# A change to a kernel

A Trainium2 kernel in Tile. Each change is traced through the code before it is run; then its result is given, and at the end why.

## The inputs

From the reference program:

~~~python
D_MODEL = 1024
BATCH = 1
SEQ = 256
DEPTH = 2
MLA_HEADS = 8
MLA_NOPE = 64
MLA_ROPE = 32
MLA_QK = MLA_NOPE + MLA_ROPE
MLA_V = 64
MLA_Q_RANK = 384
MLA_KV_RANK = 256
ROPE_BASE = 10000.0
Q_BLOCK = 128
GLA_HEADS = 4
GLA_DK = 64
GLA_DV = 128
GLA_GATE_RANK = 16
GLA_TAU = 16.0
GLA_CHUNK = 64
S5_CH = 512
S5_GROUP = 16
S5_GROUPS = S5_CH // S5_GROUP
S5_STATE = 64
S5_DT_MIN = 0.001
S5_DT_MAX = 0.1
N_BRANCH = 3
BRANCH_W = 512
D_FF = 4 * D_MODEL
EPS = 1e-6
IN_SIZES = (MLA_Q_RANK, MLA_KV_RANK, MLA_ROPE,
            GLA_HEADS * GLA_DK, GLA_HEADS * GLA_DK, GLA_HEADS * GLA_DV, GLA_GATE_RANK, GLA_HEADS * GLA_DV,
            S5_CH,
            N_BRANCH * D_MODEL)
D_IN = sum(IN_SIZES)
DEPTH_2 = 1
HEAD_DIM = 64
HEADS_PER_GROUP = 8
DILATED_GROUPS = ((128, 1), (512, 4), (2048, 16))
N_GROUPS = len(DILATED_GROUPS)
N_ATTN_HEADS = N_GROUPS * HEADS_PER_GROUP
ATTN_W = N_ATTN_HEADS * HEAD_DIM
ATTN_OUT_W = HEADS_PER_GROUP * HEAD_DIM
BLOCK = 128
RMS_EPS = 1e-6
def setup_inputs(seed=0):
    out = dict(first_inputs(seed))
    for name, value in second_inputs(seed + 1).items():
        if name != "x":
            out[name + "_2"] = value
    return out
def setup_inputs(seed=0):
    import zlib
    import numpy as np
    out = dict(_drawn_inputs(seed))
    spreads = {}
    factors = {'mla_q_norm_g': 8.0,
     'mla_kv_norm_g': 8.0,
     'mla_q_head_g': 8.0,
     'mla_k_head_g': 8.0,
     'gla_b_gate': 2.752,
     'gla_out_g': 5.876,
     's5_lam_re': 64.0,
     's5_b_re': 3.423,
     's5_b_im': 3.375,
     's5_c_re': 3.444,
     's5_c_im': 3.448,
     's5_b_glu': 48.772,
     'gate_b': 8.0,
     'rel_bias_table_2': 8.005,
     'b_glu_2': 18.075,
     'b_dw_2': 9.731,
     'b_conv_ln_2': 18.719,
     'b_conv_out_2': 12.407,
     'g_post_ffn_2': 8.524,
     'g_pre_mix_2': 6.216,
     'g_conv_ln_2': 6.663,
     'g_post_mix_2': 7.252}
    for name, (base, spread) in spreads.items():
        noise = np.random.default_rng([zlib.crc32(name.encode()), seed]).standard_normal(out[name].shape)
        drawn = base * np.exp(spread * noise) if base else spread * noise
        out[name] = __import__('jax').numpy.asarray(drawn.astype(out[name].dtype))
    for name, factor in factors.items():
        out[name] = (out[name] * factor).astype(out[name].dtype)
    return out
~~~

## The kernel

This version passes the check below. Parts that the changes do not touch are left out, as marked.

~~~python
import math
from contextlib import ExitStack
import numpy as np
import concourse.bass as bass
import concourse.tile as tile
from concourse import mybir
from concourse._compat import with_exitstack
F32 = mybir.dt.float32
F32R = mybir.dt.float32r
U32 = mybir.dt.uint32
AF = mybir.ActivationFunctionType
OP = mybir.AluOpType
AX = mybir.AxisListType
P = 128
S = 256
D = 1024
EPS = 1e-6
NEG = -1e30
BIG = 3.0e38
PI = math.pi
# ... lines 21 to 24 left out
TWO_PI_LO = 2.0 * math.pi - 6.28125
GELU_C = math.sqrt(2.0 / math.pi)
# ... lines 27 to 34 left out
def _pp_cols():
    cols, n = {}, 0
    for l in range(2):
        for name, w in _PP1:
            cols[name, l] = (n, n + w)
            n += w
    for name, w in _PP2:
        cols[name] = (n, n + w)
        n += w
    return cols, n
PP_COLS, PP_N = _pp_cols()
_CST = [("ident", 128), ("ones", 128), ("cmask", 256), ("gmask", 128), ("reset", 256), ("iota", 64),
        ("cos", 32), ("sin", 32)]
CST_COLS = {}
# ... lines 49 to 53 left out
def f_blocks(w, l, c0, nk, n=1):
    return [(w, l, k, c0 + P * j, c0 + P * (j + 1)) for j in range(n) for k in range(nk)]
def t_blocks(w, l, ks, c0, c1):
    return [(w, l, k, c0, c1) for k in ks]
# ... lines 58 to 60 left out
        out += [("w_in", l, k, C_GLR, C_GLR + 16), (None, 16), ("w_in", l, k, C_KPE, C_KPE + 32)]
    return out
def blk_w(b):
    return b[1] if b[0] is None else b[4] - b[3]
class Plan:
# ... lines 66 to 71 stand in the diff
        self.items.append((blocks, fn))
    def do(self, fn):
        self.items.append((None, fn))
    def step(self, gen, n=1, pri=0):
# ... lines 76 to 88 left out
    def units(self):
        return [b for b, _ in self.items if b is not None]
# ... lines 91 to 104 left out
def make(k, tc, ins, out, dbg=None):
    nc = tc.nc
    plan = Plan()
    k.nc, k.tc = nc, tc
# ... lines 109 to 116 stand in the diff
    def mm_f(ps, H, L, aH, aL, nk, off=0, m=P):
        for i in range(nk):
            w = slice((off + i) * m, (off + i + 1) * m)
            nc.tensor.matmul(ps, H[:, w], aH[:, i, :], start=(i == 0), stop=False)
            nc.tensor.matmul(ps, H[:, w], aL[:, i, :], start=False, stop=False)
            nc.tensor.matmul(ps, L[:, w], aH[:, i, :], start=False, stop=(i == nk - 1))
    def mm_t(ps, aH, aL, ki, t, H, L, cols, start, stop):
# ... lines 124 to 130 stand in the diff
        o = sm(n, f"rsq{n}") if out is None else out
        nc.gpsimd.tensor_tensor(o, m, k.mhalf[:, 0:1].to_broadcast([P, n]), op=OP.pow)
        return o
    def mm_tile():
        return k.ps_mm.tile([P, 512], F32, tag="mm", name="mm")
    def acc_tile():
        return k.ps_acc.tile([P, 512], F32, tag="acc", name="acc")
# ... lines 138 to 141 left out
    def t2(name="t2", shape=(P, 512), dt=F32):
        return k.main.tile(list(shape), dt, tag="t2", name=name)
    def t1(name="t1", shape=(P, 256), dt=F32):
        return k.main.tile(list(shape), dt, tag="t1", name=name)
    def behind(first, second):
        tc.add_manual_dep(second.ins, first.ins.name,
                          mybir.DependencyInfo(mybir.DependencyClass.Sync, mybir.DependencyReason.DATA))
    def dump(name, ap):
        if dbg is not None and name in dbg:
            nc.sync.dma_start(dbg[name], ap)
    def dump_x(name):
        if dbg is not None and name in dbg:
            for t in range(2):
                nc.sync.dma_start(dbg[name][:, t, :], k.xt[t])
    k.__dict__.update(split=split, mm_f=mm_f, mm_t=mm_t, sm=sm, rsq=rsq, mm_tile=mm_tile,
                      behind=behind, acc_tile=acc_tile, tr_tile=tr_tile, t4=t4, t2=t2, t1=t1, dump=dump, dump_x=dump_x)
    return plan
def norm_rs(k, ss, eps=EPS * D):
    m = k.sm(1, "nm")
    k.nc.vector.tensor_scalar(m, ss[:, 0:1], ss[:, 1:2], eps, op0=OP.add, op1=OP.add)
    return k.rsq(m, 1)
def transpose_half(k, t, q, src, g, dst):
    nc = k.nc
    ts = slice(t * P, (t + 1) * P)
    ps = {"m": k.mm_tile, "a": k.acc_tile, "t": k.tr_tile}[NT[2 * t + q]]()
    for j in range(4):
        c = q * 4 + j
# ... lines 169 to 175 stand in the diff
def sumsq(k, src_half, ss, h):
    junk = k.nrm.tile([P, 512], F32, tag="junk", name="junk")
    k.nc.scalar.activation(junk, src_half, AF.Square, accum_out=ss[:, h:h + 1])
def raw_pair(k):
# ... lines 180 to 182 left out
def pair_of(h):
    return lambda c: (h[0], h[1], c)
def x_half(t, h, k):
    return k.xt[t][:, h * 512:(h + 1) * 512]
def residual_raw(k, t, accs, scale, g, dst):
    nc = k.nc
    with k.tc.high_priority(PRI_N):
        for h in range(2):
            xs = x_half(t, h, k)
            if scale is None:
# ... lines 193 to 195 left out
            transpose_half(k, t, h, k.xt[t], g, dst)
def token_ss(k, t):
    ss = k.sm(2, f"ss{t}")
    for h in range(2):
        sumsq(k, x_half(t, h, k), ss, h)
    return ss
def norm_full(k, t, rsn, ss, gb, dst):
    nc = k.nc
    rs = norm_rs(k, ss)
    nc.vector.tensor_scalar(rsn[:, t:t + 1], rs, math.sqrt(D), None, op0=OP.mult)
    xn = k.nrm.tile([P, D], F32, tag="xn", name="xn")
    nc.vector.scalar_tensor_tensor(xn, k.xt[t], rsn[:, t:t + 1], gb, op0=OP.mult, op1=OP.mult)
    for q in range(2):
        transpose_half(k, t, q, xn, None, dst)
def row_tile(k, i, name):
    gb = k.t4(name)
    k.nc.sync.dma_start(gb, k.ins["rows"][i:i + 1, :].partition_broadcast(P))
    return gb
def post_residual(k, t, accs, gb, eps=EPS * D):
    nc = k.nc
    ss = k.sm(2, "ssp")
# ... lines 217 to 220 left out
    sumsq(k, accs[0], ss, 0)
    scaled(0)
    sumsq(k, accs[1], ss, 1)
    rs = norm_rs(k, ss, eps)
    scaled(1)
    for h in range(2):
        xs = x_half(t, h, k)
        nc.vector.scalar_tensor_tensor(xs, ag[h], rs, xs, op0=OP.mult, op1=OP.add)
        yield h, slice(h * 512, (h + 1) * 512), xs
def spill_x(k, t):
    k.nc.sync.dma_start(k.xd[t], k.xt[t])
def full_norm(k, st, row, h):
    gb = row_tile(k, row, "gnorm")
    st.rsn = k.small.tile([P, 2], F32, tag="rsn", name="rsn")
    for t in range(2):
        norm_full(k, t, st.rsn, token_ss(k, t), gb, pair_of(h))
    st.hrs = k.small.tile([P, 2], F32, tag="hrs", name="hrs")
    k.nc.vector.tensor_scalar(st.hrs, st.rsn, 0.5, None, op0=OP.mult)
def load_x(k, src):
    k.xt = []
    for t in range(2):
        x = k.t4(f"x{t}")
        k.nc.sync.dma_start(x, src[t])
        k.xt.append(x)
def new_h(k):
    hH = k.act.tile([P, 8, S], F32R, tag="hH", name="hH")
    hL = k.act.tile([P, 8, S], F32R, tag="hL", name="hL")
    return hH, hL
def s5_setup(k, l, st):
    nc = k.nc
    pp = k.pp
    sp = k.s5p
    lre, lim, ldt = pp("lre", l), pp("lim", l), pp("ldt", l)
    def v(name):
        return sp.tile([P, 16], F32, tag=name, name=name)
    def raw(name, i):
        t = k.t2(name, (P, 32, 16))
        nc.sync.dma_start(t.rearrange("p a i -> p (a i)"), k.ins["s5p"][l, :, i * 512:(i + 1) * 512])
        return t
    st.c, st.cs = raw("s5c", 2), raw("s5cs", 3)
    b, bs = raw("s5b", 0), raw("s5bs", 1)
# ... lines 262 to 272 left out
    st.f, st.r, st.ET, st.F = f, r, {}, {}
# ... lines 274 to 308 left out
    st.EL = sp.tile([P, 2, 4, 16, 2], F32, tag="EL", name="EL")
    for c in range(2):
        nc.scalar.activation(st.EL[:, 0, :, :, c], LR, AF.Copy)
        nc.scalar.activation(st.EL[:, 1, :, :, c], LI, AF.Copy, scale=(-1.0, 1.0)[c])
    for x, c in ((st.c, 1), (st.cs, 0)):
        xv = x.rearrange("p (j c) i -> p c j i", c=2)[:, c]
        nc.scalar.activation(xv, xv, AF.Copy, scale=-1.0)
    st.b, st.bs = b, bs
# ... lines 317 to 321 left out
    for c in range(2):
        nc.scalar.activation(bs.rearrange("p (j c) i -> p c j i", c=2)[:, c],
                             b.rearrange("p (j c) i -> p c j i", c=2)[:, 1 - c], AF.Copy)
# ... lines 325 to 336 left out
def s5_expand(k, dst, src):
    for g in range(2):
        rows, cols = slice(64 * g, 64 * g + 64), slice(16 * g, 16 * g + 16)
# ... lines 340 to 355 left out
        ps = pts[hq]
# ... lines 357 to 360 left out
    st.F[ct] = s5_powers(k, st, "s5f", 4, st.c, st.cs, ct, OP.subtract)
# ... lines 362 to 364 left out
    ps = k.tr_tile()
# ... lines 366 to 398 left out
    st.Sn = k.t4("Sn", (P, 16, 64))
    nc.scalar.activation(st.Sn, rm, AF.Sin, scale=-TWO_PI_DN)
    nc.scalar.activation(ph, rm, AF.Sin, scale=PI)
    nc.scalar.activation(ph, ph, AF.Square)
    nc.scalar.activation(ph, ph, AF.Copy, scale=-2.0, bias=1.0)
    st.C = ph
    nc.vector.tensor_tensor(rm, bcm(k.reset[:, 0:64], 16), bcl(r4, 64), op=OP.mult)
    st.D = rm
# ... lines 407 to 410 left out
    ps = k.tr_tile()
# ... lines 412 to 417 left out
    ps = k.acc_tile()
# ... lines 419 to 447 left out
    ps = k.acc_tile()
# ... lines 449 to 470 left out
    st.y = k.t4("s5y", (P, 4, S))
# ... lines 472 to 484 left out
    st.g2 = k.t4("s5g2", (P, 4, S))
    nc.vector.scalar_tensor_tensor(st.g2, w, 1.0, y, op0=OP.add, op1=OP.mult)
    st.gH = k.t4("s5gH", (P, 4, S), F32R)
    st.gL = k.t4("s5gL", (P, 4, S), F32R)
    k.split(st.gH, st.gL, st.g2, 0.5)
    st.oH = k.t4("s5oH", (P, 4, S), F32R)
    st.oL = k.t4("s5oL", (P, 4, S), F32R)
def s5_glu_tile(k, l, st, n, H, L, off):
    nc = k.nc
    ps = k.mm_tile()
# ... lines 495 to 500 left out
def gla(k, l, st):
    nc = k.nc
    pp = k.pp
    bg = pp("bgate", l)
    ps = k.acc_tile()
# ... lines 506 to 534 left out
    ps = k.tr_tile()
    for tt in range(2):
# ... lines 537 to 542 left out
        ps = k.acc_tile()
        psv = ps.rearrange("p (a b c) -> p a b c", a=2, b=2)
        rows = slice(64 * par, 64 * par + 64)
        for tt in range(2):
# ... lines 547 to 549 left out
        for tt in range(2):
# ... lines 551 to 572 left out
    st.goH = k.t4("goH", (P, 4, S), F32R)
    st.goL = k.t4("goL", (P, 4, S), F32R)
# ... lines 575 to 581 left out
        for tt, T, half in todo:
# ... lines 583 to 586 left out
        for tt, T, half in todo:
# ... lines 588 to 592 left out
    for tt in range(2):
        ss = k.sm(4, "gss")
# ... lines 595 to 614 left out
    ps = k.tr_tile()
# ... lines 616 to 623 left out
    st.rs = k.small.tile([P, 4], F32, tag="mla_rs", name="mla_rs")
    k.rsq(m, 4, st.rs)
    st.rs2 = k.small.tile([P, 4], F32, tag="mla_rs2", name="mla_rs2")
# ... lines 627 to 629 left out
    ps = k.tr_tile()
# ... lines 631 to 634 left out
    st.ssk = k.sm(2, "ssk")
# ... lines 636 to 638 left out
    st.kr = k.small.tile([P, 2, 32], F32, tag="kr", name="kr", bufs=1)
# ... lines 640 to 646 left out
def rope_tables(k, l, st):
    nc = k.nc
    st.gA, st.gB = [], []
    cos, sin = k.cos.rearrange("p (t c) -> p t c", t=2), k.sin.rearrange("p (t c) -> p t c", t=2)
    for i, nm in enumerate(("qrow", "krow")):
        g = k.pp(nm, l)
        gA = k.small.tile([P, 2, 32], F32, tag=f"gA{i}", name=f"gA{i}", bufs=1)
        gB = k.small.tile([P, 2, 32], F32, tag=f"gB{i}", name=f"gB{i}", bufs=1)
# ... lines 655 to 661 left out
def mla_q_evac(k, l, st, t, ps):
# ... lines 663 to 666 left out
    ss = k.sm(4, "qss")
    nc.vector.tensor_reduce(ss, sq, axis=AX.X, op=OP.add)
    nc.vector.tensor_scalar(ss, ss, st.rs2[:, t:t + 1], 1.0 / 96, op0=OP.mult, op1=OP.mult)
    nc.vector.tensor_scalar(ss, ss, EPS, None, op0=OP.add)
    rh = k.rsq(ss, 4)
# ... lines 672 to 674 left out
    ra = k.small.tile([P, 4, 32], F32, tag="ropea", name="ropea", bufs=1)
    rb = k.small.tile([P, 4, 32], F32, tag="ropeb", name="ropeb")
    gA, gB = st.gA[0][:, t], st.gB[0][:, t]
    nc.vector.tensor_tensor(ra, qn[:, :, 64:96], bcm(gA, 4), op=OP.mult)
    nc.vector.tensor_tensor(rb[:, :, 0:16], qn[:, :, 80:96], bcm(gB[:, 0:16], 4), op=OP.mult)
    nc.vector.tensor_tensor(rb[:, :, 16:32], qn[:, :, 64:80], bcm(gB[:, 16:32], 4), op=OP.mult)
    nc.vector.tensor_add(qn[:, :, 64:96], ra, rb)
    return qn
def mla_kv_evac(k, l, st, t, ps, v):
# ... lines 684 to 687 left out
    ss = k.sm(4, "kss")
    nc.vector.tensor_reduce(ss, sq, axis=AX.X, op=OP.add)
    nc.vector.tensor_scalar(ss, ss, st.rs2[:, 2 + t:3 + t], st.ssk[:, t:t + 1], op0=OP.mult, op1=OP.add)
    nc.vector.tensor_scalar(ss, ss, 1.0 / 96, EPS, op0=OP.mult, op1=OP.add)
    rh = k.rsq(ss, 4)
# ... lines 693 to 696 left out
    st.made = nc.vector.tensor_tensor(kn[:, :, 64:96], bcm(st.kr[:, t], 4), bcl(rh, 32), op=OP.mult)
    nc.scalar.activation(v, psv[:, :, 64:128], AF.Copy, scale=st.rs[:, 2 + t:3 + t])
    return kn
def mla_attn(k, l, st, hf):
# ... lines 701 to 706 left out
    def turn_qk(pr):
        pts = [k.tr_tile(), k.acc_tile()]
        for ps, src in zip(pts, (st.qn[hf], st.kn[hf])):
            for hh in hs:
                for t in range(2):
                    k.behind(made, nc.tensor.transpose(ps[0:96, (2 * hh + t) * P:(2 * hh + t + 1) * P],
                                                       src[t][:, 2 * pr + hh, :], k.ident))
        qk[pr] = []
        for ps, g in zip(pts, ("qhg", "khg")):
            dst = k.t2("mla_T", (P, 2, S))
            nc.scalar.activation(dst[0:96].rearrange("p a b -> p (a b)"), ps[0:96], AF.Copy,
                                 scale=k.pp(g, l)[0:96, :])
            qk[pr].append(dst)
    def scores(pr):
        qT, kT = qk.pop(pr)
        pss = [k.acc_tile() for _ in hs]
# ... lines 723 to 742 left out
    def turn_p(pr):
        pts = [k.tr_tile(), k.acc_tile()]
# ... lines 745 to 749 left out
        for hh in hs:
            pTs[pr].append(k.t2("mla_pT"))
            last[pr] = nc.scalar.activation(pTs[pr][hh][:, 0:384], pts[hh][:, 0:384], AF.Copy)
    def values(pr):
        pos[pr] = k.acc_tile()
# ... lines 755 to 759 left out
    def evac(pr):
        k.split(st.moH[:, 2 * hf + pr], st.moL[:, 2 * hf + pr], pos[pr][:, 0:S])
# ... lines 762 to 775 left out
    evac(0)
# ... lines 777 to 783 left out
    evac(1)
    yield
class TAcc:
    def __init__(self, k, n, hold=None):
        self.k, self.n, self.hold = k, n, HOLD if hold is None else hold
        self.accs = [[k.acc_tile() for _ in range(2)] for _ in range(2)]
        self.held = []
    def mm(self, u, t, aH, aL, ki, H, L, hs=(0, 1)):
        for h in hs:
            self.k.mm_t(self.accs[t][h], aH, aL, ki, t, H, L, slice(h * 512, (h + 1) * 512),
                        u == 0, u == self.n - 1)
    def unit(self, u, aH, aL, ki, H, L):
        self.mm(u, 0, aH, aL, ki, H, L)
        if u < self.n - self.hold:
            self.mm(u, 1, aH, aL, ki, H, L)
        else:
            self.held.append((u, 1, aH, aL, ki, H, L))
    def finish(self):
        for h in range(2):
# ... lines 803 to 809 stand in the diff
        def run(H, L):
            if u == 0:
                box["ps"] = [k.acc_tile(), k.acc_tile()]
            for j in range(2):
                aH, aL, i = src()(2 * u + j)
                k.mm_t(box["ps"][0], aH, aL, i, 0, H, L, slice(512 * j, 512 * j + 512),
                       u == 0 and j == 0, u == 3 and j == 1)
            held.append((u, H, L))
            if u == 3:
                evac(0, box["ps"][0])
                for uu, HH, LL in held:
                    for j in range(2):
                        aH, aL, i = src()(2 * uu + j)
                        k.mm_t(box["ps"][1], aH, aL, i, 1, HH, LL, slice(512 * j, 512 * j + 512),
                               uu == 0 and j == 0, uu == 3 and j == 1)
                evac(1, box["ps"][1])
        return run
# ... lines 827 to 834 stand in the diff
        H, L = k.t4("fH4", (P, 4, S), F32R), k.t4("fL4", (P, 4, S), F32R)
        for n in range(4):
            hid[n] = (H[:, n:n + 1], L[:, n:n + 1])
        hid["4"] = H, L
    H, L = hid["4"]
    ts = slice(t * P, (t + 1) * P)
    ps = k.tr_tile()
# ... lines 842 to 847 stand in the diff
        k.mm_f(ps[:, :S], H, L, st.hH, st.hL, nk)
        with k.tc.high_priority(PRI_E):
            evac(ps)
    plan.unit(blocks, run)
def plan_layer(k, plan, l, st, st_next, row_next):
    nc = k.nc
    def gv_evac(t, ps):
        if t == 0:
            st.gv = k.t4("gv", (P, 2, 512))
        nc.scalar.activation(st.gv[:, t], ps, AF.Copy, scale=st.rsn[:, t:t + 1])
# ... lines 858 to 864 stand in the diff
        th = k.t2("grth")
        nc.scalar.activation(th, ps, AF.Tanh, scale=st.hrs[:, t:t + 1])
        nc.vector.scalar_tensor_tensor(st.sr[:, t], th, 1.0, ps, op0=OP.add, op1=OP.mult)
    t_cols(k, plan, st, "gr", "w_in", l, C_GR, gr_evac, lambda: st.raw, gains)
    def su_evac(n):
        def run(ps):
            if n == 0:
                st.su = k.t4("su", (P, 4, 4, 64))
            nc.scalar.activation(st.su[:, n], ps[:, :S].rearrange("p (n s) -> p s n", s=4), AF.Copy)
        return run
    def kg_evac(ps):
        st.kg = k.t1("kg")
        nc.scalar.activation(st.kg[0:64], ps[0:64, :S], AF.Copy)
    def gqk_evac(name, n, scale):
        def run(ps):
            if n == 0:
                setattr(st, name, k.t2(name, (P, 2, S)))
            nc.scalar.activation(getattr(st, name)[:, n], ps[:, :S], AF.Copy, scale=scale)
        return run
    def lat_evac(name, gname, n):
        def run(ps):
            H = k.main.tile([P, 1, S], F32R, tag="lat", name=name + "H")
            L = k.main.tile([P, 1, S], F32R, tag="lat", name=name + "L")
            k.split(H[:, 0], L[:, 0], ps[:, :S], k.pp(gname, l)[:, n:n + 1])
# ... lines 889 to 894 left out
    st.gt = {}
    st.cqH, st.cqL, st.cqsq, st.ckvH, st.ckvL, st.ckvsq = {}, {}, {}, {}, {}, {}
    def gate_evac(b, n):
        def evac(ps):
# ... lines 899 to 901 left out
            nc.scalar.activation(st.gt[b, n // 2][:, n % 2], ps[:, :S], AF.Tanh, scale=0.5,
                                 bias=k.pp("gateb", l)[:, i:i + 1])
        return evac
    st.mrg = {}
    st.mH, st.mL = {}, {}
    order = []
    def br(b, n2):
        w, src = (("w_br_mla", "mo"), ("w_br_gla", "go"), ("w_br_s5", "o"))[b]
# ... lines 910 to 912 left out
        def run(H, L):
            aH, aL = getattr(st, src + "H"), getattr(st, src + "L")
            ps = k.mm_tile()
            for j in range(2):
                k.mm_f(ps[:, j * S:(j + 1) * S], H, L, aH, aL, 4, 4 * j)
# ... lines 918 to 925 left out
            if mode == 2:
                mH = k.t2("mH", (P, 2, S), F32R)
                mL = k.t2("mL", (P, 2, S), F32R)
                k.split(mH, mL, m, 0.5)
# ... lines 930 to 937 left out
    def uq(hf):
        def first(H, L):
# ... lines 940 to 943 left out
            st.qps = [k.acc_tile(), k.acc_tile()]
# ... lines 945 to 954 left out
    def ukv(hf):
        def run(H, L):
            st.kn[hf] = []
            for t in range(2):
                ps = k.acc_tile()
# ... lines 960 to 963 left out
    st.qn, st.kn = {}, {}
    fns = {"glu": glu, "uq": uq, "ukv": ukv}
    def cols(name, c0, evac):
        def emit(n):
            f_unit(k, plan, st, f_blocks("w_in", l, c0 + n * P, 8), evac(n))
        fns[name] = emit
    cols("su", C_SU, su_evac)
    cols("gq", C_GQ, lambda n: gqk_evac("gq", n, 0.125))
    cols("gk", C_GK, lambda n: gqk_evac("gk", n, 1.0))
    cols("cq", C_CQ, lambda n: lat_evac("cq", "qg", n))
    cols("ckv", C_CKV, lambda n: lat_evac("ckv", "kvg", n))
    def kg(n):
        def run(H, L):
            ps = k.mm_tile()
            k.mm_f(ps[0:64, :S], H, L, st.hH, st.hL, 8, m=64)
# ... lines 979 to 981 left out
    for b in range(3):
        cols(f"g{b}_", C_GT + b * D, lambda n, b=b: gate_evac(b, n))
# ... lines 984 to 986 left out
    for tok in SCHED[l].split():
# ... lines 988 to 994 left out
    box = {}
    def wout(n):
        def run(H, L):
            if n == 0:
                box["a"] = TAcc(k, 8)
                load_x(k, k.ins["x"].rearrange("(t p) d -> t p d", p=P) if l == 0 else k.xd)
            box["a"].unit(n, st.mH.pop(n), st.mL.pop(n), 0, H, L)
        plan.unit(t_blocks("w_out", l, (n,), 0, D), run)
    for n2 in range(4):
        br((set(range(3)) - set(order[:2])).pop(), n2)
# ... lines 1005 to 1009 left out
    def norm2():
        a = box["a"]
        h = new_h(k)
        g = k.pp("n2g", l)
        residual_raw(k, 0, a.accs[0], None, g, pair_of(h))
        a.finish()
        residual_raw(k, 1, a.accs[1], None, g, pair_of(h))
        st.hH, st.hL = h
        st.r2 = k.small.tile([P, 2], F32, tag="r2", name="r2")
        for t in range(2):
            ss = token_ss(k, t)
# ... lines 1021 to 1036 left out
    def ff1(n):
        def evac(ps):
# ... lines 1039 to 1041 left out
            hH = k.t1("fH", (P, 1, S), F32R)
            hL = k.t1("fL", (P, 1, S), F32R)
# ... lines 1044 to 1046 left out
    def ff2(n):
        def run(H, L):
            if n == 0:
                box["f"] = TAcc(k, 32)
            hH, hL = hid.pop(n)
# ... lines 1052 to 1057 left out
    nxt = 0
# ... lines 1059 to 1073 left out
        nx.raw = raw_pair(k)
# ... lines 1075 to 1080 left out
        nx.hH, nx.hL = h
# ... lines 1082 to 1084 left out
    st.hb = k.small.tile([P, 4], F32, tag="hb", name="hb")
# ... lines 1086 to 1093 left out
    st.cv = k.main.tile([P, 8, S], F32, tag="cv", name="cv")
# ... lines 1095 to 1123 left out
def tok_bcast(k, v):
    nc = k.nc
    ps = k.acc_tile()
    for t in range(2):
        dg = k.small.tile([P, P], F32, tag="diag", name="diag", bufs=1)
        nc.vector.tensor_scalar(dg, k.ident, v[:, t:t + 1], None, op0=OP.mult)
        nc.tensor.matmul(ps[:, t * P:(t + 1) * P], k.ones, dg, start=True, stop=True)
    return ps
# ... lines 1132 to 1137 left out
    ps = k.tr_tile()
# ... lines 1139 to 1144 left out
def conv_ln(k, st):
    nc = k.nc
    cv = [st.cv[:, 4 * i:4 * i + 4] for i in range(2)]
    ps = chan_sum(k, cv, True)
# ... lines 1149 to 1156 left out
    ps = chan_sum(k, sq, False)
# ... lines 1158 to 1161 left out
    rb = tok_bcast(k, rs)[:, :S]
    yield
    st.cH = [k.t4("cH", (P, 4, S), F32R) for _ in range(2)]
    st.cL = [k.t4("cL", (P, 4, S), F32R) for _ in range(2)]
    for h, c in enumerate(cv):
        nc.vector.tensor_tensor(c, c, bcm(rb, 4), op=OP.mult)
# ... lines 1168 to 1181 left out
    ps = k.tr_tile()
# ... lines 1183 to 1188 left out
def attn2(k, st, sp):
# ... lines 1190 to 1203 left out
        ps = [k.acc_tile() for _ in hs]
# ... lines 1205 to 1214 left out
    for i in hs:
# ... lines 1216 to 1222 left out
        for b, cs in enumerate(blocks):
            scaled = nc.scalar.activation(s[i][:, :, cs], s[i][:, :, cs], AF.Copy, scale=sm[:, b:b + 1])
        yield
    pTs, last = {}, {}
    def turn(g):
        pTs[g] = []
        pts = [k.tr_tile(), k.acc_tile()]
# ... lines 1230 to 1233 left out
        for i in hs:
            pTs[g].append(k.t2("pT2"))
            last[g] = nc.scalar.activation(pTs[g][i][:, 0:384].rearrange("p (b c) -> p b c", b=3)[:, :, ::-1],
                                           pts[i][:, 0:384].rearrange("p (b c) -> p b c", b=3), AF.Copy)
# ... lines 1238 to 1247 left out
    po = k.acc_tile()
# ... lines 1249 to 1257 left out
    k.split(st.aoH[:, sp], st.aoL[:, sp], po[:, 0:S])
    yield
def plan_second(k, plan, st):
    nc = k.nc
    Q0, K0, V0, A0, G0, ZA, ZC = 0, 1536, 3072, 4608, 5632, 6656, 7680
    st.v2, st.q, st.k, st.u = {}, {}, {}, {}
    def gains(u):
        return [k.pp("gpre")[:, i:i + 1] for i in (2 * u, 2 * u + 1)]
    def v_cols(g):
        def evac(t, ps):
            if t == 0:
                st.v2[g] = k.t4(f"v2_{g}", (P, 2, 512))
            if g < RAW_V:
                nc.scalar.activation(st.v2[g][:, t], ps, AF.Copy, scale=st.rsn[:, t:t + 1])
            else:
                nc.scalar.activation(st.v2[g][:, t], ps, AF.Copy)
        if g < RAW_V:
            t_cols(k, plan, st, "v", "w_in_2", 0, V0 + 512 * g, evac, lambda: st.raw, gains)
        else:
            t_cols(k, plan, st, "v", "w_in_2", 0, V0 + 512 * g, evac, lambda: pair_of((st.hH, st.hL)))
    def glu_a(i):
        def evac(ps):
            st.ga = k.t1("ga")
            nc.scalar.activation(st.ga, ps[:, :S], AF.Identity, bias=k.pp("bglua")[:, i:i + 1])
        f_unit(k, plan, st, f_blocks("w_in_2", 0, A0 + i * P, 8), evac)
    def glu_gate(i):
        def evac(ps):
            th = k.t1("g2th")
            nc.scalar.activation(th, ps[:, :S], AF.Tanh, scale=0.5, bias=k.pp("bglug")[:, i:i + 1])
# ... lines 1287 to 1290 left out
        f_unit(k, plan, st, f_blocks("w_in_2", 0, G0 + i * P, 8), evac)
    def qk_unit(nm, c0, tl, key, scale):
        def evac(ps):
# ... lines 1294 to 1297 left out
            nc.scalar.activation(o, ps[:, :S].rearrange("p (t c) -> p t c", t=2) if nm == "q" else ps[:, :S],
                                 AF.Copy, scale=scale)
            (st.q if nm == "q" else st.k)[key] = d
        f_unit(k, plan, st, f_blocks("w_in_2", 0, c0 + tl * P, 8), evac)
    def z_unit(d, c0, n):
        def evac(ps):
# ... lines 1304 to 1306 left out
        f_unit(k, plan, st, f_blocks("w_in_2", 0, c0 + n * P, 8), evac)
    za, zc, mm, m1, box = {}, {}, {}, {}, {}
    def merge(n2):
# ... lines 1310 to 1313 left out
        k.split(mH, mL, a, 0.5)
# ... lines 1315 to 1328 left out
    def conv_out(n):
        def run(H, L):
# ... lines 1331 to 1338 left out
            nc.scalar.activation(x, ps[:, :S], AF.Identity, bias=k.pp("bconv")[:, n:n + 1])
# ... lines 1340 to 1346 left out
    def mix(n):
        def run(H, L):
            if n == 0:
                box["a"] = TAcc(k, 8)
                load_x(k, k.xd)
            mH, mL = mm.pop(n)
            box["a"].unit(n, mH, mL, 0, H, L)
        plan.unit(t_blocks("w_mix_out_2", 0, (n,), 0, D), run)
    def heads():
        st.aoH = k.t4("aoH", (P, 4, S), F32R)
        st.aoL = k.t4("aoL", (P, 4, S), F32R)
# ... lines 1358 to 1364 left out
    for tok in SCHED2.split():
# ... lines 1366 to 1369 left out
            plan.drain(*chains[tok[1:]])
        else:
            fns[name](int(n))
    def norm2():
# ... lines 1374 to 1400 stand in the diff
            nc.vector.tensor_mul(s, ps[:, :S], st.rsB)
            nc.scalar.activation(s, s, AF.Silu)
            sg[i] = s
        f_unit(k, plan, st, f_blocks("w_ffn_in_2", 0, i * P, 8), evac)
    def ffu(i):
        def evac(ps):
            s = sg.pop(i)
            nc.vector.tensor_tensor(s, ps[:, :S], s, op=OP.mult)
            hH = k.t1("fH", (P, 1, S), F32R)
            hL = k.t1("fL", (P, 1, S), F32R)
            k.split(hH[:, 0], hL[:, 0], s)
            hid[i] = (hH, hL)
        f_unit(k, plan, st, f_blocks("w_ffn_in_2", 0, FFN_H + i * P, 8), evac)
    def ffo(i):
        def run(H, L):
            if i == 0:
                box["f"] = TAcc(k, 22)
            hH, hL = hid.pop(i)
            box["f"].unit(i, hH, hL, 0, H, L)
        plan.unit(t_blocks("w_ffn_out_2", 0, (i,), 0, D), run)
    def g4_evac(t, ps):
        sg["4", t] = k.t2("ffs4")
        nc.scalar.activation(sg["4", t], ps, AF.Silu, scale=st.rsn[:, t:t + 1])
    def u4_evac(t, ps):
        s = sg.pop(("4", t))
# ... lines 1426 to 1432 stand in the diff
        ffu(i)
        for _ in range(2 if i < 7 else 1):
            ffo(nxt)
            nxt += 1
    ffo(21)
    def fin():
        a = box["f"]
        gb = row_tile(k, 1, "gpost")
        nc.vector.tensor_scalar(gb, gb, math.sqrt(D), None, op0=OP.mult)
        for t in range(2):
            if t:
                a.finish()
            with k.tc.high_priority(PRI_M):
                for _, cs, xs in post_residual(k, t, a.accs[t], gb, st.eps2[:, t:t + 1]):
                    nc.sync.dma_start(k.out[t * P:(t + 1) * P, cs], xs)
    plan.do(fin)
AHEAD = 3
PRI_W = 1
PRI_E = 1
# ... lines 1452 to 1459 stand in the diff
    "g2_3 g2_4 a !s g2_0 g2_1 a a a a a g2_6 a a a glu0 a uq1 glu1 a g2_7 b2_0 g2_5 b2_1 ukv1 b b g0_6 b b b g0_0 "
    "b2_2 b b g0_1 g0_4 g0_2 b2_3 b g0_3 !a b !b g0_7 g0_5",
    "kg gk0 gq0 su0 su1 su3 su2 s s cq0 gq1 s l gk1 s s l s cq1 s cq2 s l l s g2_0 ckv0 l ckv1 l s s s g2_1 t l t "
    "s g2_2 g2_3 l uq0 ukv0 l l a !s glu0 a !l a g2_4 a glu1 a g2_7 a g2_5 g2_6 a b2_0 b2_1 b2_2 uq1 a b2_3 ukv1 "
# ... lines 1464 to 1477 left out
def build_plan(k, tc, ins, out, dbg=None):
    plan = make(k, tc, ins, out, dbg)
    k.ins, k.out = ins, out
    sts = [K(), K(), K()]
    plan.do(lambda: first(k, sts[0]))
    plan_layer(k, plan, 0, sts[0], sts[1], 3)
    plan_layer(k, plan, 1, sts[1], sts[2], 4)
    plan_second(k, plan, sts[2])
# ... lines 1486 to 1507 stand in the diff
    nc.sync.dma_start(k.cst[:, P:], k.ins["cst"][:, P:])
    nc.sync.dma_start(k.wg, k.ins["wg"])
    h = new_h(k)
    full_norm(k, st, 2, h)
    st.hH, st.hL = h
    for name, l in (("outg", 0), ("outg", 1), ("gateb", 0), ("gateb", 1), ("bglug", None), ("wdw", None)):
        nc.vector.tensor_scalar(k.pp(name, l), k.pp(name, l), 0.5, None, op0=OP.mult)
_SMALL_INS = ["x", "cst", "pp", "wg", "s5p", "oneh", "rtab", "rows"]
@with_exitstack
def tile_kernel(ctx: ExitStack, tc: tile.TileContext, wst, x, cst, pp, wg, s5p, oneh, rtab, rows, out, dbg=None):
    nc = tc.nc
    k = K()
    ins = dict(x=x, cst=cst, pp=pp, wg=wg, s5p=s5p, oneh=oneh, rtab=rtab, rows=rows)
    plan = build_plan(k, tc, ins, out, dbg)
    pool = lambda name, bufs=1, **kw: ctx.enter_context(tc.tile_pool(name=name, bufs=bufs, **kw))
    PS = bass.MemoryType.PSUM
    const = pool("const")
    k.small = pool("small", 2)
    k.s5p = pool("s5p")
    k.act = pool("act")
    wraw = pool("wraw", 3)
    whl = pool("whl", 4)
# ... lines 1530 to 1532 left out
    k.tr_y = k.acc_tile
    k.dram = pool("dr", 1, space=bass.MemoryType.DRAM)
    k.xd = k.dram.tile([2, P, D], F32, tag="xd", name="xd")
    k.cst = const.tile([P, CST_N], F32, name="cst")
    k.ppt = const.tile([P, PP_N], F32, name="ppt")
# ... lines 1538 to 1541 left out
    def ppf(name, l=None):
        a, b = PP_COLS[name] if l is None else PP_COLS[name, l]
        return k.ppt[:, a:b]
    k.pp = ppf
# ... lines 1546 to 1555 left out
        def tile(self, shape, dt, tag, name):
            return self.pool.tile(shape, dt, tag=tag, name=name, bufs=self.bufs[tag])
# ... lines 1558 to 1563 left out
        def tile(self, shape, dt, tag, name):
            if tag == "xn":
                return k.t4(name)
            return k.t2(name)
    k.nrm = Nrm()
    units = plan.units()
    offs, o = [], 0
    for b in units:
# ... lines 1572 to 1604 stand in the diff
def _rel_bucket(d):
    f = np.float32
    df = np.maximum(d, 1).astype(f)
    large = 16 + (np.log(df / f(16)) / f(math.log(2048 / 16)) * f(16)).astype(np.int32)
    return np.where(d < 16, d, np.minimum(large, 31))
def _constants():
    f = np.float32
    c = np.zeros((P, CST_N), f)
    def put(name, a):
        lo, hi = CST_COLS[name]
        c[:, lo:hi] = a
# ... lines 1616 to 1636 left out
def _pack(inp):
    f = np.float32
    A = {n: np.asarray(v) for n, v in inp.items()}
    def cols(v):
        return v.reshape(-1, P).T
    pp = np.zeros((P, PP_N), f)
    def put(key, a):
        lo, hi = PP_COLS[key]
        pp[:a.shape[0], lo:hi] = a
    for l in range(2):
        for nm, src in (("n1g", "norm1_g"), ("n2g", "norm2_g"), ("gateb", "gate_b"), ("qg", "mla_q_norm_g"),
                        ("kvg", "mla_kv_norm_g"), ("bgate", "gla_b_gate"), ("bglu", "s5_b_glu"),
                        ("outg", "gla_out_g")):
            put((nm, l), cols(A[src][l]))
        put(("d", l), cols(A["s5_d"][l].reshape(-1)))
        for nm, src in (("qhg", "mla_q_head_g"), ("khg", "mla_k_head_g")):
            v = np.ones((96, 1), f)
            v[:64, 0] = A[src][l][:64]
            put((nm, l), v)
        for nm, src in (("qrow", "mla_q_head_g"), ("krow", "mla_k_head_g")):
            put((nm, l), np.broadcast_to(A[src][l][64:96], (P, 32)))
        for nm, src in (("lre", "s5_lam_re"), ("lim", "s5_lam_im")):
            put((nm, l), A[src][l].reshape(16, P).T)
        put(("ldt", l), np.repeat(A["s5_log_dt"][l].reshape(16, 2).T, 64, axis=0))
    for nm, src in (("gpre", "g_pre_mix_2"), ("gffn", "g_pre_ffn_2"), ("bdw", "b_dw_2"), ("gln", "g_conv_ln_2"),
                    ("bln", "b_conv_ln_2"), ("bconv", "b_conv_out_2")):
        put(nm, cols(A[src][0]))
    put("bglua", cols(A["b_glu_2"][0][:D]))
    put("bglug", cols(A["b_glu_2"][0][D:]))
# ... lines 1666 to 1674 left out
    return {
        "x": A["x"].reshape(S, D),
        "cst": cst,
        "pp": pp,
# ... lines 1679 to 1685 left out
def _unit_order():
    return build_plan(K(), None_TC(), {}, None).units()
class None_TC:
    nc = None
def _stream(inp):
    A = {n: np.asarray(v) for n, v in inp.items()}
    parts = []
    for blocks in _unit_order():
        row = []
        for b in blocks:
            if b[0] is None:
                row.append(np.zeros((P, b[1]), np.float32))
            else:
                w, l, r, c0, c1 = b
                row.append(A[w][l][r * P:(r + 1) * P, c0:c1])
# ... lines 1701 to 1703 left out
def kernel(**inputs):
    import concourse.bacc as _bacc
    import concourse.tile as _tile
    from concourse import mybir as _mybir
    from concourse.bass_utils import run_bass_kernel_spmd as _run
    host = {"wst": _stream(inputs), **_pack(inputs)}
    nc = _bacc.Bacc("TRN2", target_bir_lowering=False, num_devices=1)
    arrays, args = {}, []
    for name in ["wst"] + _SMALL_INS:
        a = np.ascontiguousarray(host[name])
# ... lines 1714 to 1720 stand in the diff
~~~

## The check

Each version is built for the chip and then run in the instruction-level simulator with its race detector on. The run must end, and the outputs must be finite and agree with the reference within bounds. A version can fail by a data race, a semaphore race, a deadlock, NaN or inf, wrong values, a read of memory that it has not written, or a refusal by the build. The simulator fills memory that was never written with NaN and refuses most reads of bytes that still belong to an earlier tile. Tile gives a tile its slot at its first write; tiles of one tag take their slots in the order in which the code first writes them, while other ready work may be reordered; a deadlock over slots is found when the kernel is built.

## Change 1, to the kernel above

~~~diff
--- before.py
+++ after.py
@@ -66,6 +66,7 @@
     def __init__(self):
         self.items = []
         self.scales = {}
+        self.late = set()
     def unit(self, blocks, fn, scale=None):
         if scale is not None:
             self.scales[len(self.units())] = scale
@@ -109,8 +110,9 @@
     plan.tc = tc
     def split(H, L, src, scale=None):
         if scale is None:
-            nc.scalar.activation(H, src, AF.Copy)
+            i = nc.scalar.activation(H, src, AF.Copy)
             nc.vector.tensor_sub(L, src, H)
+            return i
         else:
             nc.scalar.activation(H, src, AF.Copy, scale=scale)
             nc.vector.scalar_tensor_tensor(L, src, scale, H.bitcast(F32), op0=OP.mult, op1=OP.subtract)
@@ -124,7 +126,7 @@
         tt = slice(t * P, (t + 1) * P)
         nc.tensor.matmul(ps, aH[:, ki, tt], H[:, cols], start=start, stop=False)
         nc.tensor.matmul(ps, aH[:, ki, tt], L[:, cols], start=False, stop=False)
-        nc.tensor.matmul(ps, aL[:, ki, tt], H[:, cols], start=False, stop=stop)
+        k.last_mm = nc.tensor.matmul(ps, aL[:, ki, tt], H[:, cols], start=False, stop=stop)
     def sm(n, name="sm"):
         return k.small.tile([P, n], F32, tag=name, name=name)
     def rsq(m, n, out=None):
@@ -169,7 +171,7 @@
         nc.tensor.transpose(ps[:, j * P:(j + 1) * P], src[:, c * P:(c + 1) * P], k.ident)
     H, L, i = dst(4 * q)
     if g is None:
-        k.split(H[:, i:i + 4, ts], L[:, i:i + 4, ts], ps.rearrange("p (c n) -> p c n", c=4))
+        return k.split(H[:, i:i + 4, ts], L[:, i:i + 4, ts], ps.rearrange("p (c n) -> p c n", c=4))
     else:
         for j in range(4):
             k.split(H[:, i + j, ts], L[:, i + j, ts], ps[:, j * P:(j + 1) * P], g[:, 4 * q + j:4 * q + j + 1])
@@ -803,7 +805,7 @@
             for a in self.held:
                 self.mm(*a, hs=(h,))
         self.held = []
-def t_cols(k, plan, st, name, w, l, c0, evac, src, gains=None, after=None):
+def t_cols(k, plan, st, name, w, l, c0, evac, src, gains=None, after={}):
     held = []
     box = {}
     def fn(u):
@@ -827,8 +829,8 @@
     for u in range(4):
         plan.unit(t_blocks(w, l, (2 * u, 2 * u + 1), c0, c0 + 512), fn(u),
                   None if gains is None else lambda u=u: gains(u))
-        if u == 0 and after is not None:
-            plan.do(after)
+        if u in after:
+            plan.do(after[u])
 def hid4(k, hid, t, r):
     nc = k.nc
     if t == 0:
@@ -842,6 +844,9 @@
     for n in range(4):
         nc.tensor.transpose(ps[:, n * P:(n + 1) * P], r[:, n * P:(n + 1) * P], k.ident)
     k.split(H[:, :, ts], L[:, :, ts], ps.rearrange("p (c n) -> p c n", c=4))
+def behind_last(k, fn):
+    with k.tc.issue_after(k.last_mm.ins):
+        fn()
 def f_unit(k, plan, st, blocks, evac, nk=8):
     def run(H, L):
         ps = k.mm_tile()
@@ -858,7 +863,7 @@
     def gains(u):
         return [k.pp("n1g", l)[:, i:i + 1] for i in (2 * u, 2 * u + 1)]
     t_cols(k, plan, st, "gv", "w_in", l, C_GV, gv_evac, lambda: st.raw, gains,
-           (lambda: second(k, st)) if l == 0 else None)
+           {AT1: lambda: behind_last(k, lambda: first_t(k, st, 1)), 2: lambda: second(k, st)} if l == 0 else {})
     def gr_evac(t, ps):
         if t == 0:
             st.sr = k.t4("sr", (P, 2, 512))
@@ -1374,27 +1379,33 @@
         a = box["a"]
         gb = row_tile(k, 0, "gpost")
         nc.vector.tensor_scalar(gb, gb, math.sqrt(D), None, op0=OP.mult)
-        h = new_h(k)
-        for t in range(2):
-            if t:
-                a.finish()
+        st.hH, st.hL = h = new_h(k)
+        st.rsn = k.small.tile([P, 2], F32, tag="rsn", name="rsn")
+        st.eps2 = k.small.tile([P, 2], F32, tag="eps2", name="eps2")
+        def tile_chain(t):
             with k.tc.high_priority(PRI_M):
                 for q, _, _ in post_residual(k, t, a.accs[t], gb):
                     transpose_half(k, t, q, k.xt[t], k.pp("gffn"), pair_of(h))
-        st.hH, st.hL = h
-        st.rsn = rsn = k.small.tile([P, 2], F32, tag="rsn", name="rsn")
-        st.eps2 = k.small.tile([P, 2], F32, tag="eps2", name="eps2")
-        for t in range(2):
+        def tile_stats(t):
             ss = token_ss(k, t)
-            nc.vector.tensor_scalar(rsn[:, t:t + 1], norm_rs(k, ss), math.sqrt(D), None, op0=OP.mult)
+            nc.vector.tensor_scalar(st.rsn[:, t:t + 1], norm_rs(k, ss), math.sqrt(D), None, op0=OP.mult)
             nc.vector.tensor_scalar(ss[:, 0:1], ss[:, 0:1], ss[:, 1:2], EPS * D, op0=OP.add, op1=OP.add)
             nc.vector.tensor_scalar(st.eps2[:, t:t + 1], ss[:, 0:1], EPS, None, op0=OP.mult)
-        rb = tok_bcast(k, rsn)
+        box["chain"], box["stats"] = tile_chain, tile_stats
+        tile_chain(0)
+        a.finish()
+    def norm2_second():
+        box["chain"](1)
+        box["stats"](0)
+    def norm2_rows():
+        rb = tok_bcast(k, st.rsn)
         st.rsB = k.t1("rsB")
         nc.scalar.activation(st.rsB, rb[:, :S], AF.Copy)
         k.dump_x("xm")
     plan.do(norm2)
     hid, sg = {}, {}
+    n0 = len(plan.units())
+    plan.late |= {n0 + 1, n0 + 2, n0 + 3}
     def ffg(i):
         def evac(ps):
             s = k.t1("ffs")
@@ -1426,7 +1437,9 @@
         nc.vector.tensor_tensor(s, ps, s, op=OP.mult)
         hid4(k, hid, t, s)
     for c0, evac in ((0, g4_evac), (FFN_H, u4_evac)):
-        t_cols(k, plan, st, "ff", "w_ffn_in_2", 0, c0, evac, lambda: pair_of((st.hH, st.hL)))
+        t_cols(k, plan, st, "ff", "w_ffn_in_2", 0, c0, evac, lambda: pair_of((st.hH, st.hL)),
+               after={} if c0 else {AT: lambda: behind_last(k, norm2_second), 2: lambda: box["stats"](1)})
+    plan.do(norm2_rows)
     nxt = 0
     for i in range(4, 22):
         ffg(i)
@@ -1452,8 +1465,10 @@
 CV = (0, 0, 1, 1)
 CONV_A = (3, 7, 11, 15, 19, 23, 27)
 NT = "mtmt"
+AT1 = 2
 PRI_N = 30
 PRI_M = 30
+AT = 1
 SCHED = (
     "su0 kg s s s su2 s su1 su3 gk0 s gq0 s gq1 s s cq0 gk1 l s cq2 s l s ckv0 l g1_1 ckv1 l s l s l l s cq1 s l "
     "s g1_2 g1_0 t s g1_4 t s l l l g1_6 g1_3 s s g1_7 !l g1_5 b1_0 s s b1_1 s b1_2 s s uq0 s b1_3 g2_2 ukv0 s "
@@ -1486,22 +1501,30 @@
     return plan
 def first(k, st):
     nc = k.nc
+    warm = k.t2("warm")
+    nc.vector.memset(warm, 0.0)
     k.xt = [k.t4(f"x{t}") for t in range(2)]
     nc.sync.dma_start(k.ident, k.ins["cst"][:, 0:P])
-    for t in range(2):
-        for h in range(2):
-            nc.sync.dma_start(x_half(t, h, k), k.ins["x"][t * P:(t + 1) * P, h * 512:(h + 1) * 512])
-        if t == 0:
-            nc.sync.dma_start(k.ppt[:, 0:8], k.ins["pp"][:, 0:8])
+    nc.sync.dma_start(x_half(0, 0, k), k.ins["x"][0:P, 0:512])
+    nc.scalar.dma_start(k.ppt[:, 0:8], k.ins["pp"][:, 0:8])
+    nc.scalar.dma_start(x_half(0, 1, k), k.ins["x"][0:P, 512:1024])
+    k.load(3)
+    for h in range(2):
+        nc.sync.dma_start(x_half(1, h, k), k.ins["x"][P:S, h * 512:(h + 1) * 512])
     nc.vector.memset(k.mhalf, -0.5)
     nc.gpsimd.memset(k.am, 0.0)
     nc.gpsimd.memset(k.W, 0.0)
     nc.gpsimd.memset(k.s5ep, 0.0)
     nc.gpsimd.memset(k.s5F, 0.0)
     st.raw = raw_pair(k)
-    for t in range(2):
-        for q in range(2):
-            transpose_half(k, t, q, k.xt[t], None, st.raw)
+    for n in (384, 384, 256):
+        ps = k.acc_tile()
+        nc.tensor.matmul(ps[:, 0:n], warm[:, 0:P], warm[:, 0:n], start=True, stop=True)
+    firsts = first_t(k, st, 0)
+    with k.tc.issue_after(firsts[0].ins):
+        k.divide(3)
+def first_t(k, st, t):
+    return [transpose_half(k, t, q, k.xt[t], None, st.raw) for q in range(2)]
 def second(k, st):
     nc = k.nc
     nc.sync.dma_start(k.ppt[:, 8:], k.ins["pp"][:, 8:])
@@ -1572,33 +1595,42 @@
         offs.append(o)
         o += P * sum(blk_w(x) for x in b)
     ready = {}
-    def fetch(i):
-        with tc.high_priority(PRI_W):
-            fetch_(i)
-    def fetch_(i):
-        n = sum(blk_w(x) for x in units[i])
-        raw = wraw.tile([P, 1024], F32, tag="raw", name="raw")
-        nc.sync.dma_start(raw[:, :n], bass.AP(tensor=wst.tensor, offset=wst.offset + offs[i], ap=[[n, P], [1, n]]))
-        H = whl.tile([P, 1024], F32R, tag="wH", name="wH")
-        L = whl.tile([P, 1024], F32R, tag="wL", name="wL")
-        if i in plan.scales:
-            lo = 0
-            for b, sc in zip(units[i], plan.scales[i]()):
-                hi = lo + blk_w(b)
-                k.split(H[:, lo:hi], L[:, lo:hi], raw[:, lo:hi], sc)
-                lo = hi
-        else:
-            k.split(H[:, :n], L[:, :n], raw[:, :n])
-        ready[i] = (H, L)
+    raws = {}
+    def load(n):
+        for i in range(len(raws), min(n, len(units))):
+            with tc.high_priority(PRI_W):
+                w = sum(blk_w(x) for x in units[i])
+                raws[i] = wraw.tile([P, 1024], F32, tag="raw", name="raw")
+                nc.sync.dma_start(raws[i][:, :w],
+                                  bass.AP(tensor=wst.tensor, offset=wst.offset + offs[i], ap=[[w, P], [1, w]]))
+    def divide(n):
+        for i in range(k.divided, min(n, len(units))):
+            with tc.high_priority(PRI_W):
+                w = sum(blk_w(x) for x in units[i])
+                H = whl.tile([P, 1024], F32R, tag="wH", name="wH")
+                L = whl.tile([P, 1024], F32R, tag="wL", name="wL")
+                if i in plan.scales:
+                    lo = 0
+                    for b, sc in zip(units[i], plan.scales[i]()):
+                        hi = lo + blk_w(b)
+                        k.split(H[:, lo:hi], L[:, lo:hi], raws[i][:, lo:hi], sc)
+                        lo = hi
+                else:
+                    k.split(H[:, :w], L[:, :w], raws[i][:, :w])
+                ready[i] = (H, L)
+            k.divided = i + 1
+    k.load, k.divide, k.divided = load, divide, 0
     done = 0
-    nxt = 0
     for blocks, fn in plan.items:
         if blocks is None:
             fn()
             continue
-        while nxt <= min(done + AHEAD, len(units) - 1):
-            fetch(nxt)
-            nxt += 1
+        for i in range(done + AHEAD + 1):
+            load(i + 1)
+            if i not in plan.late or i <= done:
+                divide(i + 1)
+            else:
+                break
         H, L = ready.pop(done)
         done += 1
         fn(H, L)
@@ -1714,7 +1746,7 @@
         arrays[f"in_{name}_dram"] = a
         args.append(nc.dram_tensor(f"in_{name}_dram", a.shape, _mybir.dt.from_np(a.dtype), kind="ExternalInput").ap())
     o = nc.dram_tensor("out_0_dram", (S, D), _mybir.dt.from_np(np.dtype("float32")), kind="ExternalOutput").ap()
-    with _tile.TileContext(nc, schedule_with_timeline_sim=True) as tc:
+    with _tile.TileContext(nc) as tc:
         tile_kernel(tc, *args, o)
     r = _run(nc, [arrays], core_ids=[0])
     return np.asarray(r.results[0]["out_0_dram"]).reshape(1, S, D)
~~~

### Trace

1. The hunks, in order.
   - `Plan.late`: a new set on the host.
   - `split` returns the ScalarE instruction when `scale is None`.
   - `mm_t` stores its last matmul in `k.last_mm`.
   - `transpose_half` returns the split's instruction when `g is None`.
   - `t_cols`: `after` becomes a dict from unit index to callback.
   - `behind_last`: runs a callback under `issue_after(k.last_mm.ins)`.
   - layer 0 "gv": `after={AT1: first_t(1), 2: second}` with `AT1 = 2`.
   - second `norm2`: split into chain(0), `norm2_second`, stats(1) and `norm2_rows`.
   - "ff" `t_cols`: an `after` dict with `AT = 1`.
   - `first`: a "warm" tile of tag t2, three warm matmuls into acc tiles, DMAs on the scalar queue, early `k.load(3)` and `k.divide(3)`.
   - `tile_kernel`: `fetch` is split into `load` and `divide`, with `late` holding divides back.
   - `kernel`: `schedule_with_timeline_sim` is dropped.

2. The dict for layer 0. `AT1` is 2, so the literal `{AT1: ..., 2: lambda: second(k, st)}` has the key 2 twice. Python keeps the last value for a repeated key. The dict is therefore `{2: second}`, and the `first_t(k, st, 1)` callback is never planned. Could `AT1` have another value at call time? The printed line at module level is `AT1 = 2`, between `NT` and `PRI_N`, and no other assignment is printed in the diff. The dict literal is evaluated when `plan_layer` runs, after the module loads, so `AT1` is 2 there.

3. Does anything else write the second half of `st.raw`? The old `first` ran `for t in range(2): for q in range(2): transpose_half(...)`. The new `first` calls `first_t(k, st, 0)` only. `transpose_half` with t=0 writes `H[:, i:i + 4, ts]` with `ts = slice(0, 128)`. Columns 128:256 of the raw pair have no writer in layer 0's printed code. `second` calls `full_norm(k, st, 2, h)`, which writes through `pair_of(h)` into the new hH/hL, not into `st.raw`. Lines 180 to 182 (the body of `raw_pair`) are left out, but it takes only `k` and has no source tile, so a fill of x there is not shown.

4. Who reads those columns? `t_cols` for "gv" in layer 0 has `src = lambda: st.raw`. Its run at u == 3 calls, for each held unit, `k.mm_t(box["ps"][1], aH, aL, i, 1, HH, LL, ...)`, and `mm_t` with t=1 takes `aH[:, ki, 128:256]`. With u=0 and j=0, ki is the raw pair's index for chunk 0, columns 128:256. "gr" reads the same source for t=1 later. These bytes were never written by the kernel: the raw tile got its slot from the t=0 split, and the rest of it is unwritten. Nothing else in the printed lines writes it between.

5. Which report comes first: a read of unwritten memory, or NaN? The simulator fills unwritten memory with NaN. The tile has a slot, since the t=0 part was written, so the build does not fail for a missing allocation. What the slot's bytes hold depends on whether the space had an earlier tenant. At the start of the kernel `st.raw` is among the first tiles, so its slot has no earlier tile on the printed lines. The matmul therefore reads NaN fill, or is stopped as a read of memory never written. The check names "a read of memory that it has not written" as a failure of its own.

6. The early loads. `first` runs as the first plan item, before any unit. `k.load` and `k.divide` are set before the item loop, and `build_plan` only records lambdas, so the attributes exist. `load(3)` writes raws 0, 1 and 2: three slots of `wraw` (bufs 3), filled. `divide(3)` writes wH/wL 0, 1 and 2 of 4 slots. At unit 0 the loop with AHEAD = 3 runs i = 0..3: `load(4)` takes the slot of raw 0, whose readers (the divide of unit 0) are already traced, then `divide(4)` fills the fourth slot. Unit 0's matmuls come next. At unit 1, i reaches 4, and wH 4 reuses slot 0; the t=1 matmuls of "gv" that hold unit 0 are traced only at u == 3. Unit 3 needs slots 0 to 3 live, and wH 4 is first written before that trace. The old code had the same distance: `while nxt <= min(done + AHEAD, ...)` fetched index 4 at done = 1. How a late reader of a reused slot is treated there lies in tile release, which depends on all accessors including later-traced ones; the distance is the unaltered one, so the change adds no new hazard here.

7. Scales need `k.pp("n1g", 0)`. `divide(3)` reads columns 0 to 5 of `k.ppt[:, 0:8]`, written by `nc.scalar.dma_start(k.ppt[:, 0:8], ...)` earlier in `first`. That closes on the tracked write.

8. The warm tile. `nc.vector.memset(warm, 0.0)` covers [128, 512] F32; the matmuls read `warm[:, 0:P]` and `warm[:, 0:n]`, n ≤ 384, all written. Each output is at most 384 fp32, within one 2 KiB bank as the Trainium skill's PSUM page requires. Three acc tiles are taken and never read; each is released after its matmul.

9. `issue_after(firsts[0].ins)`. `first_t` returns `transpose_half` results; `g` is None, so the split's ScalarE instruction comes back, not None. The edge goes from that instruction to the ScalarE work of the divides. The split depends on x tile 0 and the identity, not on the divides, so no cycle forms.

10. The second `norm2`. "ff" with c0 = 0 has `after={1: norm2_second, 2: stats(1)}`. For t=0, the units read chunks of t=0 of the new h, written by `tile_chain(0)`. `norm2_second` runs after u=1 and writes t=1 through `tile_chain(1)`; held t=1 matmuls are traced at u=3. `rsn[:, 0:1]` is written by stats(0) in that same callback, before `evac(0)` at u=3; stats(1) runs after u=2. `norm2_rows` reads both columns after both t_cols. The keys 1 and 2 differ here, so both callbacks survive, unlike the dict of step 2.

11. `plan.late` holds units n0+1 to n0+3. At done = n0 the loop breaks at i = n0+1, with only raw n0+1 prefetched; at done = n0+1, `i <= done` divides it. Every `ready.pop(done)` finds its entry. That closes.

12. Weighing: the duplicate key drops the second token tile's transposes, and the first `t_cols` reads raw columns 128:256 that no printed line writes. This is met on every schedule, in the early units, before any later doubt. The expected report is the read of never-written memory, with NaN as the close alternative should the read itself be let through.

Verdict before the run: it reads memory that it has not written, or goes out of bounds (chance of passing: 3 in 100).

### Result

The version read memory that it had not written, or went out of bounds.

~~~text
RuntimeError: Attempt to read data for sbuf tensor rH_120 (id: 20) accessed memory that's uninitialized
~~~

## Trying a fix

Steps 2 and 4 found this: `rH_120` is likely the raw pair's H half, whose columns 128:256 lost their writer to the repeated key 2. A repair must give `first_t(k, st, 1)` its own key below 3; the "ff" dict's 1 and 2 already differ.

~~~diff
--- before.py
+++ after.py
@@ -1466,5 +1466,5 @@
 CONV_A = (3, 7, 11, 15, 19, 23, 27)
 NT = "mtmt"
-AT1 = 2
+AT1 = 1
 PRI_N = 30
 PRI_M = 30
~~~

With keys 1 and 2 both callbacks are planned: `first_t(k, st, 1)` writes columns 128:256 after unit 1, and the first t=1 matmuls are traced at u == 3. `second` still sets `st.rsn` before `evac(0)`. The new risk lies in what the early failure hid: the moved second-norm callbacks. Their traced order closes, so a pass is likely. Chance of passing: 85 in 100.

The patched version passed the check.

The pass confirms that a key of its own restores the writer of columns 128:256; the patched version was not run on a chip. The patch cures the fault and gives up no part of the change: the transposes of t=1 stay behind the last matmul, now that of unit 1. That `rH_120` is the raw pair's H half rests on left-out lines. The "ff" dict would lose `norm2_second` the same way if `AT` became 2. A key of its own is not the only repair, as "must" has it: by the code, one callback at key 2 that runs both would also plan the writer before the reads at `u == 3` (not run). The other hunks were not tested alone.

## Why change 1 failed

The deciding rule is Python's and shows in the code: in a dict literal, the last value of a repeated key replaces the earlier one, without an error. Before the change, `first` itself ran `transpose_half` for both token tiles, and `after` was a single callback, so no key could drop a writer.

A chip would be harmed too: by the code, token rows 128 to 255 of layer 0's "gv" and "gr" would be computed from whatever SBUF held (not run).

The trace in hindsight. The forecast was right. Steps 2 to 4 decided it: the repeated key, the single remaining writer, and the t=1 reader. Step 5 left open whether the read or NaN is reported first; the message settles it as the read. Step 3 rested on left-out lines for `raw_pair`; the patched version passes with `first_t(k, st, 1)` planned again, which bears that reading out.

To carry over. When callbacks are placed by a dict keyed on tunable constants, evaluate the keys: two equal keys silently drop the earlier callback, and here with it the only writer of half a tile.
